# A change to a kernel

A Trainium2 kernel in Tile. Each change is traced through the code before it is run; then its result is given, and at the end why.

## The inputs

From the reference program:

~~~python
D_MODEL = 1024
BATCH = 1
SEQ = 256
DEPTH = 2
CONV_W = D_MODEL // 4
CONV_WIDTH = 31
DIFF_HEADS = 4
DIFF_HD = D_MODEL // 16
DIFF_VD = 2 * DIFF_HD
DN_HEADS = 4
DN_HD = D_MODEL // 16
DN_CONV = 5
DN_CHUNK = 64
Q_BLOCK = 128
ROPE_THETA = 10000.0
MIX_WIDTH = CONV_W + DIFF_HEADS * DIFF_VD + DN_HEADS * DN_HD
D_FF = 11 * D_MODEL // 4
N_EXPERTS = 8
TOP_K = 2
D_FF_EXPERT = 7 * D_MODEL // 2
N_DENSE = (DEPTH + 1) // 2
N_MOE = DEPTH // 2
DEEPNORM_ALPHA = (2 * DEPTH) ** 0.25
DEEPNORM_BETA = (8 * DEPTH) ** -0.25
LN_EPS = 1e-5
PROJ_SIZES = (2 * CONV_W,
              DIFF_HEADS * 2 * DIFF_HD,
              DIFF_HEADS * 2 * DIFF_HD,
              DIFF_HEADS * DIFF_VD,
              3 * DN_HEADS * DN_HD,
              DN_HEADS * DN_HD,
              2 * DN_HEADS,
              2 * DN_HEADS)
PROJ_DIM = sum(PROJ_SIZES)
DEPTH_2 = 1
GRID_W = 64
N_HEADS = 8
N_KV_HEADS = 2
HEAD_DIM = 64
GQA_GROUP = N_HEADS // N_KV_HEADS
LRU_BLOCKS = 8
LRU_C = 8.0
def setup_inputs(seed=0):
    out = dict(first_inputs(seed))
    for name, value in second_inputs(seed + 1).items():
        if name != "x":
            out[name + "_2"] = value
    return out
def setup_inputs(seed=0):
    import zlib
    import numpy as np
    out = dict(_drawn_inputs(seed))
    spreads = {}
    factors = {'conv_dw_b': 2.954,
     'conv_ln_g': 5.244,
     'conv_ln_b': 4.141,
     'diff_subln_g': 4.656,
     'dn_norm_g': 8.0,
     'norm1_g_2': 3.325,
     'q_norm_g_2': 25.804,
     'k_norm_g_2': 29.026,
     'ba_f_2': 64.0,
     'bx_f_2': 33.913,
     'ba_b_2': 64.0,
     'bx_b_2': 46.804,
     'norm2_g_2': 14.404,
     'up_conv_b_2': 29.499,
     'final_g_2': 7.941,
     'lru_conv_b_2': 7.78}
    for name, (base, spread) in spreads.items():
        noise = np.random.default_rng([zlib.crc32(name.encode()), seed]).standard_normal(out[name].shape)
        drawn = base * np.exp(spread * noise) if base else spread * noise
        out[name] = __import__('jax').numpy.asarray(drawn.astype(out[name].dtype))
    for name, factor in factors.items():
        out[name] = (out[name] * factor).astype(out[name].dtype)
    return out
~~~

## The kernel

This version passes the check below. Parts that the changes do not touch are left out, as marked.

~~~python
import math
from contextlib import ExitStack, nullcontext
import numpy as np
import concourse.bass as bass
import concourse.tile as tile
from concourse import mybir
from concourse._compat import with_exitstack
F32 = mybir.dt.float32
F32R = mybir.dt.float32r
I32 = mybir.dt.int32
AF = mybir.ActivationFunctionType
OP = mybir.AluOpType
AX = mybir.AxisListType
PSUM = bass.MemoryType.PSUM
S = 256
D = 1024
P = 128
ORDER = ("ddggddddcaadacgadadaacdadd", "ddggdcddddaagadaacaacdddad")
PATS = (("G", "G", "", "G", "VVG", "VG"), ("VG", "", "G", "G", "VG", "G"))
TAPS = 2
STEPS = "R mb E B3 RT ET bk kd qd szg rot0 rot1 vv pT qdT wT qkT Q2 oc".split()
ENGS = ("VVVGGVGVGGAAAAAAAAA", "VGVVVVVGGGAAAAAAVVA")
HOLD = (2, 2)
HOLD0 = 4
WARM = (6, 4, 14, 0)
WARM0 = 38
ORDER2 = "lllqqqqlqyylllqq"
PATS2 = ("VG", "G", "VG", "VG", "VVG")
WIDE = 192
FOLLOW = ((0, 1, 0, 1, 0, 1, 0), (1, 0, 1, 0, 1, 0, 1), (2, 3, 2, 3, 2, 3, 2), (1, 0, 1, 0, 1, 0, 1))
MORE = 3
KT = D // P
ALPHA = 4.0 ** 0.25
LN_EPS = 1e-5
UNIT = 4 * 272
CONST_COLS = {}
# ... lines 37 to 40 left out
    same = half[:, None] == half[None, :]
    m = np.arange(64)
    out = []
    def put(name, a):
        a = np.asarray(a, np.float32).reshape(P, -1)
        CONST_COLS[name] = (sum(x.shape[1] for x in out), a.shape[1])
        out.append(a)
# ... lines 48 to 84 left out
CONSTS = constants()
class K:
    def __init__(self, tc, ctx, a):
        self.tc, self.ctx, self.a = tc, ctx, a
        self.nc = tc.nc
        self.V, self.A, self.G, self.T = self.nc.vector, self.nc.scalar, self.nc.gpsimd, self.nc.tensor
        self.const = self.pool("const", 1)
        self.wp = self.pool("wp", 1)
        self.xp = self.pool("xp", 1)
        self.ps = ctx.enter_context(tc.tile_pool(name="ps", bufs=1, space=PSUM))
# ... lines 95 to 99 left out
        self.half_neg = self.const.tile([P, 1], F32, name="half_neg")
        self.G.memset(self.half_neg, -0.5)
        self.zero = self.const.tile([P, P], F32R, name="zero")
# ... lines 103 to 105 left out
    def pool(self, name, bufs):
        return self.ctx.enter_context(self.tc.tile_pool(name=name, bufs=bufs))
    def consts(self, pool, a, b, eng=None):
        self.n += 1
        t = pool.tile([P, b - a], F32, name=f"cst{a}_{self.n}")
        (eng or self.A).dma_start(t, self.a["cst"][:, a:b])
        self.cst.append((a, b, t))
    def c(self, name, pat=None, **kw):
        o, n = CONST_COLS[name]
        a, b, t = [x for x in self.cst if x[0] <= o < x[1]][-1]
        ap = t[:, o - a:o - a + n]
        return ap.rearrange(pat, **kw) if pat else ap
    def bank(self, tag="mm", bufs=None):
        self.n += 1
        bufs = bufs or 4
        return self.ps.tile([P, 512], F32, tag=tag, name=f"{tag}{self.n}", bufs=bufs)
    def load(self, ap, n=4096):
        src = self.raws[self.chunk % len(self.raws)]
        self.chunk += 1
        raw = src[0].tile([P, 4096], F32, tag="raw", name=f"raw{self.chunk}", bufs=src[1]) if isinstance(src, tuple) else src
        self.nc.sync.dma_start(raw[:, :n], ap)
        return raw
    def split(self, src, shape, H=None, L=None, eng=None):
        self.n += 1
        hold = None
        if H is None:
            a, b = shape
            if self.hold:
                eng, hold = self.hold.pop(0)
            H = self.wp.tile([P, UNIT], F32R, tag="wH", name=f"wH{self.n}", bufs=4)[:, :a * b].rearrange(
                "p (a b) -> p a b", a=a)
            L = self.wp.tile([P, UNIT], F32R, tag="wL", name=f"wL{self.n}", bufs=4)[:, :a * b].rearrange(
                "p (a b) -> p a b", a=a)
        self.A.copy(H, src)
        with self.tc.issue_after(hold.ins) if hold else nullcontext():
            (eng or self.V).tensor_tensor(L, src, H.bitcast(F32), OP.subtract)
        return H, L
    def mm3(self, out, lh, ll, rh, rl, start, stop):
        self.T.matmul(out, lhsT=lh, rhs=rh, start=start, stop=False)
        self.T.matmul(out, lhsT=lh, rhs=rl, start=False, stop=False)
        return self.T.matmul(out, lhsT=ll, rhs=rh, start=False, stop=stop)
    def transpose(self, out, in_):
        n = in_.shape[0]
        self.tlast = self.T.transpose(out, in_, self.c("ident")[:n, :n])
    def rsqrt(self, out, src, scale, eps):
        self.V.tensor_scalar(out, src, scale, eps, op0=OP.mult, op1=OP.add)
        n = out.shape[1]
        return self.G.tensor_tensor(out, out, self.half_neg.to_broadcast([P, n]), OP.pow)
    def to_T(self, xn, HT, LT, width=D, t=None, tag="mm"):
        m = min(4, width // P)
        if t is None:
            for t in range(2):
                self.to_T(xn[:, t], HT, LT, width, t, tag)
        else:
            for k in range(0, width // P, m):
# ... lines 161 to 164 left out
                o = (slice(None), slice(k, k + m), slice(t * P, (t + 1) * P))
                ca = self.A.copy(HT[o], v)
                last = self.V.tensor_tensor(LT[o], v, HT[o].bitcast(F32), OP.subtract)
            return last, ca
    def xT_tiles(self, name):
        return (self.xp.tile([P, KT, S], F32R, tag="xTH", name=name + "H", bufs=1),
                self.xp.tile([P, KT, S], F32R, tag="xTL", name=name + "L", bufs=1))
    def load_x(self, xT, xH, xL):
        for i in range(2):
            ks = slice(i * 4, i * 4 + 4)
            xf = self.load(xT[:, i * 1024:i * 1024 + 1024], 1024)[:, 0:1024].rearrange("p (k s) -> p k s", k=4)
            self.split(xf, None, xH[:, ks], xL[:, ks])
    def unit_eng(self, pat):
        self.un = getattr(self, "un", -1) + 1
        return self.G if pat and pat[self.un % len(pat)] == "G" else self.V
    def step(self, name):
        return {"V": self.V, "G": self.G, "A": self.A}[ENGS[self.layer][STEPS.index(name)]]
    def copy(self, name, out, in_):
        e = self.step(name)
        (e.copy if e is self.A else e.tensor_copy)(out, in_)
    def scale(self, name, out, in_, by):
        e = self.step(name)
        e.mul(out, in_, by) if e is self.A else e.tensor_scalar(out, in_, by, None, op0=OP.mult)
    def proj_T2(self, b, src, xH, xL, pat=None):
        for j in range(2):
            H, L = self.split(src[:, :, j * P:j * P + P], (KT, P), eng=self.unit_eng(pat))
            for k in range(KT):
                last = self.mm3(b[:, j * 256:j * 256 + 256], H[:, k], L[:, k], xH[:, k, :], xL[:, k, :], k == 0,
                                k == KT - 1)
        return last
    def proj_nat(self, outs, src, m, xH, xL, k0=0, first=0, last=KT - 1, pat=None):
        n, N = src.shape[1:]
        for j0 in range(0, n, m):
            H, L = self.split(src[:, j0:j0 + m], (m, N), eng=self.unit_eng(pat))
            for j in range(m):
                k = k0 + j0 + j
                for t in range(2):
                    xs = slice(t * P, (t + 1) * P)
                    self.mm3(outs[t], xH[:, k, xs], xL[:, k, xs], H[:, j], L[:, j], k == first, k == last)
    def layer_norm(self, r, t, g, b, add=None):
        V = self.V
# ... lines 206 to 219 left out
    def row(self, ap, tag="row", bufs=1):
        self.n += 1
        r = self.mp.tile([P, D], F32, tag=tag, name=f"row{self.n}", bufs=bufs)
        self.A.dma_start(r, ap.partition_broadcast(P))
        return r
    def add_norm(self, xn, t, acc, g, b):
        def add(n, r):
            self.V.scalar_tensor_tensor(r, r, ALPHA, acc[n], op0=OP.mult, op1=OP.add)
        return self.layer_norm(xn, t, g, b, add)
    def rms(self, xn, t, g, dst, add=None):
# ... lines 230 to 242 left out
    def warm(self, n, after=None):
        b = self.bank()
        z = self.zero[:, None, :].to_broadcast([P, 4, P])
        with self.tc.issue_after(after.ins) if after else nullcontext():
            for i in range(n):
                last = self.T.matmul(b.rearrange("p (a b) -> p a b", a=4), lhsT=self.zero, rhs=z, start=i == 0, stop=i == n - 1)
        return last
    def finish(self, xn, p, mm, HT, LT, after=None):
        if WARM[0]:
            self.warm(WARM[0], mm)
        for t in range(2):
            last, self.last = self.to_T(xn[:, t], HT, LT, t=t)
            if after:
                after(t)
            if t == 0 and mm and WARM[1]:
                self.warm(WARM[1], self.tlast)
        self.hold = [(self.G, p)] * HOLD[0] + [(self.V, last)] * HOLD[1]
    def softplus(self, x, out, tag):
        V = self.V
        ax, ex, z2 = (self.sm(list(x.shape), tag + c, 1) for c in "abc")
        V.scalar_tensor_tensor(ax, x, -1.0, x, op0=OP.mult, op1=OP.max)
        self.A.activation(ex, ax, AF.Exp, scale=-1.0)
        V.tensor_scalar(ax, ex, 2.0, None, op0=OP.add)
# ... lines 266 to 271 left out
        V.scalar_tensor_tensor(out, out, 1.0, ex, op0=OP.add, op1=OP.mult)
        V.tensor_scalar(ax, x, 0.0, None, op0=OP.max)
        V.scalar_tensor_tensor(out, out, 2.0, ax, op0=OP.mult, op1=OP.add)
    def sm(self, shape, tag, bufs=4):
        self.n += 1
        return self.mp.tile(shape, F32, tag="sm_" + tag, name=f"sm_{tag}{self.n}", bufs=bufs)
    def wk(self, cols, tag, bufs):
        self.n += 1
        return self.mp.tile([P, cols], F32, tag=tag, name=f"{tag}{self.n}", bufs=bufs)
    def mixer(self, layer, xn, xH, xL, after):
        V, A, G, T, a = self.V, self.A, self.G, self.T, self.a
# ... lines 283 to 285 left out
        def part(o, cols):
            r = self.load(w_in[P * o:P * (o + KT * cols)].rearrange("(p n) -> p n", p=P), KT * cols)
            return r[:, 0:KT * cols].rearrange("p (k f) -> p k f", k=KT)
# ... lines 289 to 294 left out
        pp = self.mp.tile([P, 98 + 512], F32, tag="pp", name=f"pp{layer}")
        dma(pp, a["mix_p"][layer])
        rows = self.mp.tile([P, 464], F32, tag="rows", name=f"rows{layer}")
# ... lines 298 to 302 left out
        else:
            rw = self.sm([P, KT, 8], "rw", 1)
            dma(rw, a["router"])
            self.rr = self.xp.tile([P, KT, 16], F32R, name="rr")
            A.copy(self.rr[:, :, 0:8], rw)
            G.tensor_tensor(self.rr[:, :, 8:16], rw, self.rr[:, :, 0:8].bitcast(F32), OP.subtract)
        def kz():
            kb = self.bank("acc")
            self.proj_T2(kb, rk, xH, xL)
            zb = [self.bank("acc"), self.bank("acc")]
            self.proj_nat([z[:, :272] for z in zb], rz, 4, xH, xL)
            return kb, zb
        def qv(i):
            b = self.bank()
            self.proj_T2(b, rqv[:, :, i * 256:i * 256 + 256], xH, xL, pat=PATS[layer][0])
            return b
# ... lines 319 to 325 left out
        held = None
        for g in ORDER[layer]:
            if g == "c" and held is not None:
                with self.tc.issue_after(held.ins):
                    next(gens[g], None)
            else:
                r = next(gens[g], None)
                if g == "a" and r is not None:
                    held = r
        for g in gens:
            assert next(gens[g], 0) == 0, g
        acc = [[self.bank("acc") for n in range(2)] for t in range(2)]
        wos = [self.load(a["w_o"][layer, n])[:, :4096].rearrange("p (k f) -> p k f", k=KT) for n in range(2)]
        for u in range(2):
            for n in range(2):
                self.proj_nat([acc[0][n], acc[1][n]], wos[n][:, u * 2:u * 2 + 2], 2, yH, yL, u * 2, pat=PATS[layer][5])
        HL = [(n, u * 2, self.split(wos[n][:, u * 2:u * 2 + 2], (2, 512), eng=self.unit_eng(PATS[layer][5])))
              for n in range(2) for u in (2, 3)]
        after = after()
        for t in range(2):
            ts = slice(t * P, (t + 1) * P)
            for n, k0, (H, L) in HL:
                for j in range(2):
                    k = k0 + j
                    mm = self.mm3(acc[t][n], yH[:, k, ts], yL[:, k, ts], H[:, j], L[:, j], False, k == KT - 1)
            after(t, acc[t], mm, yH, yL)
        return yH, yL
    def after_mixer(self, layer, xn):
        g, b = self.row(self.a["ln"][layer, 0], "s5"), self.row(self.a["ln"][layer, 1], "s2")
        def after(t, acc, mm, yH, yL):
            p = self.add_norm(xn, t, acc, g, b)
            if t == 1:
                self.finish(xn, p, mm, yH, yL, (lambda t: self.logits(t, yH, yL)) if layer == 1 else None)
        return after
    def gates(self, rows, shared):
        V, A, G, T = self.V, self.A, self.G, self.T
# ... lines 362 to 364 left out
        for t in range(2):
            V.tensor_copy(gb[:, t], zb[t][:, 256:272])
        dth = lambda ap: ap.rearrange("p d (t h) -> p d t h", t=2)
        beta, beth, xa, pz, g = (self.sm([P, 2, 8], t, 1) for t in ("beta", "beth", "xa", "pz", "g"))
        A.activation(dth(beth), gb[:, :, 0:8].rearrange("p t (d h) -> p d t h", d=2), AF.Tanh, scale=0.5)
        nega = self.sm([P, 8], "nega", 1)
        A.activation(nega, a_log, AF.Exp)
# ... lines 372 to 377 left out
        V.tensor_scalar(beta, beth, 1.0, 0.5, op0=OP.add, op1=OP.mult)
        V.tensor_scalar(beth, beta, 0.5, None, op0=OP.mult)
# ... lines 380 to 388 left out
        G.tensor_scalar(ng, norm_g, 0.5, None, op0=OP.mult)
        th = self.wk(512, "t512", 4)
        for t in range(2):
            ts = slice(t * 256, t * 256 + 256)
            A.activation(th[:, ts], zb[t][:, 0:256], AF.Tanh, scale=0.5)
            V.scalar_tensor_tensor(sz[:, ts], th[:, ts], 1.0, zb[t][:, 0:256], op0=OP.add, op1=OP.mult)
        r3 = sz.rearrange("p (r d) -> p r d", d=64)
        self.step("szg").tensor_tensor(r3, r3, ng[:, None, :].to_broadcast([P, 8, 64]), OP.mult)
        shared["sz"] = sz
    def spread(self, dst, eng, vec, mask):
        eng.tensor_tensor(dst.rearrange("p (d r m) -> p d r m", d=2, m=64),
                          vec[:, :, :, None].to_broadcast([P, 2, 8, 64]),
                          self.c(mask, "p (d m) -> p d m", d=2)[:, :, None, :].to_broadcast([P, 2, 8, 64]), OP.mult)
    def decay(self, dst, src, bd):
        bd = self.c(bd, "p (d c) -> p d c", d=2)
        for d in range(2):
            b = self.bank("acc")
            self.T.matmul(b, lhsT=bd[:, d], rhs=src[:, d * 512:d * 512 + 512], start=True, stop=True)
            self.A.activation(dst[:, d * 512:d * 512 + 512], b, AF.Exp)
    def deltanet(self, kz, qv, pp, rows, yH, yL, shared):
        V, A, G, T = self.V, self.A, self.G, self.T
# ... lines 410 to 413 left out
        def short(i, src):
            for j in range(2):
                sr, dst, jj = src[:, j * 256:j * 256 + 256], cq[:, i, j], 2 * i + j
                A.activation(dst, sr, AF.Copy, scale=cw[:, jj * 5 + 2:jj * 5 + 3])
                for tap in (0, 1, 3, 4):
                    off = tap - 2
                    lo, hi = max(0, -off), S - max(0, off)
                    V.scalar_tensor_tensor(dst[:, lo:hi], sr[:, lo + off:hi + off], cw[:, jj * 5 + tap:jj * 5 + tap + 1],
                                           dst[:, lo:hi], op0=OP.mult, op1=OP.add)
            th = self.wk(512, "t512", 4).rearrange("p (j s) -> p j s", j=2)
            A.activation(th, cq[:, i], AF.Tanh, scale=0.5)
            V.scalar_tensor_tensor(cq[:, i], th, 1.0, cq[:, i], op0=OP.add, op1=OP.mult)
        def natural(i):
            b = self.bank("acc")
            for t in range(2):
                for j in range(2):
                    self.transpose(b[:, t * 256 + j * P:t * 256 + j * P + P], cq[:, i, j, t * P:(t + 1) * P])
            return b
        qkn = self.slot("qkn").rearrange("p (i n) -> p i n", i=2)
        def unit(i, scale):
            b = natural(i)
            sq = self.wk(512, "t512", 4)
# ... lines 436 to 484 left out
        W = self.wk(512, "t512", 4)[:, 0:256].rearrange("p (i j) -> p i j", i=16)
# ... lines 486 to 490 left out
        def flip(out, src):
            fo, fs = out.rearrange("p i j -> p (i j)"), src.rearrange("p i j -> p (i j)")
            V.tensor_scalar(fo, fs, mf, None, op0=OP.mult)
            V.scalar_tensor_tensor(fo, fs[:, ::-1], mbk, fo, op0=OP.mult, op1=OP.add)
# ... lines 495 to 525 left out
        def padded(tag, src):
            t = self.slot(tag).rearrange("p (s m) -> p s m", m=64)
            A.activation(t[:, :, 0:32], src, AF.Copy, scale=sel32[:, 0:1])
            V.tensor_scalar(t[:, :, 32:64], src, sel32[:, 1:2], None, op0=OP.mult)
            return t
# ... lines 531 to 535 left out
        Q = self.wk(512, "t512", 4).rearrange("p (s m) -> p s m", m=32)
# ... lines 537 to 562 left out
        TT = self.slot("TT").rearrange("p (s m) -> p s m", m=64)
# ... lines 564 to 574 left out
        RT, ET = self.slot("RT"), self.slot("ET")
# ... lines 576 to 593 left out
        V.tensor_scalar(eG8, eG, 0.125, None, op0=OP.mult)
        def scaled(dst, nat, vec, eng=V):
            n = vec.shape[1]
            eng.tensor_tensor(dst.rearrange("p (d r n) -> p d r n", d=n, n=64),
                            nat.rearrange("p (r n) -> p r n", n=64)[:, None].to_broadcast([P, n, 8, 64]),
                            vec[:, :, :, None].to_broadcast([P, n, 8, 64]), OP.mult)
            return dst.rearrange("p (s m) -> p s m", m=64)
# ... lines 601 to 606 left out
        QK = ET.rearrange("p (s m) -> p s m", m=64)
# ... lines 608 to 610 left out
        for d in range(2):
            qd = scaled(self.wk(512, "t512", 4), qkn[:, 0], eG8[:, d:d + 1], self.step("qd"))
            b = self.bank("acc")
            for r in range(4):
                self.transpose(b[:, r * P:(r + 1) * P], qd[:, 2 * r:2 * r + 2].rearrange("p s m -> p (s m)"))
            self.copy("qdT", qdT[:, d * 512:d * 512 + 512], b)
        qdT = qdT.rearrange("p (d t e c) -> p d t e c", d=2, t=2, e=2)
        yield
        u, wT = self.slot("u").rearrange("p (s n) -> p s n", s=4), self.slot("wT")
        for d in range(2):
# ... lines 621 to 624 left out
            for h2 in range(2):
# ... lines 626 to 628 left out
                else:
                    A.copy(u[hv[h2], 1 - h2::2], src[:, ::-1])
        for h2 in range(2):
            hs = hv[h2]
            b = self.bank("acc")
            for d in range(2):
                for r in range(8):
                    o = (d * 4 + r // 2) * 64
                    T.matmul(b[hv[r % 2], o:o + 64], lhsT=bk[hs, d * 8 + r], rhs=TT[hs, d * 8 + r], start=True, stop=True)
            self.copy("wT", wT[:, h2 * 512:h2 * 512 + 512], b)
        wT = wT.rearrange("p (a d t e c) -> p a d t e c", a=2, d=2, t=2, e=2)
        yield
        o = [self.bank("acc"), self.bank("acc")]
        xb = [self.bank("acc"), self.bank("acc")]
        for b in o:
            T.matmul(b[:, 0:P], lhsT=self.zero, rhs=self.zero, start=True, stop=False)
        St = None
        for st in range(4):
            where = []
            for d in range(2):
                n = st if d == 0 else 3 - st
                where.append((n // 2, n % 2, hv[n % 2]))
            vnew = self.wk(256, "vnew", 1).rearrange("p (r e n) -> p r e n", r=2, e=2)
            us = u[:, st].rearrange("p (r e n) -> p r e n", r=2, e=2)
            if st:
                for e in range(2):
                    for d, (t, h2, hs) in enumerate(where):
                        for hp in range(2):
                            T.matmul(xb[e][hs, hp * 64:hp * 64 + 64], lhsT=wT[hv[e], h2, d, t, hp], rhs=St[hv[e], d, hp], start=True, stop=True)
                    V.tensor_tensor(vnew[:, :, e], us[:, :, e], xb[e][:, 0:128].rearrange("p (r n) -> p r n", r=2), OP.subtract)
            else:
                V.tensor_copy(vnew, us)
            if st < 3:
                Sn = self.wk(256, "S", 2).rearrange("p (d e n) -> p d e n", d=2, e=2)
                for d, (t, h2, hs) in enumerate(where):
                    if st:
                        V.tensor_tensor(Sn[:, d], St[:, d], dS[:, h2, d, t, :, None].to_broadcast([P, 2, 64]), OP.mult)
                    for h in range(4):
                        T.matmul(xb[h2][hv[h % 2], 128 + (h // 2) * 64:192 + (h // 2) * 64], lhsT=kd[hs, d * 8 + t * 4 + h],
                                 rhs=vnew[hs, h // 2, h % 2], start=True, stop=True)
                    sb = xb[h2][:, 128:256].rearrange("p (e n) -> p e n", e=2)
                    if st:
                        V.tensor_tensor(Sn[:, d], Sn[:, d], sb, OP.add)
# ... lines 672 to 684 left out
        sz = shared["sz"]
        r3 = lambda ap: ap.rearrange("p (r d) -> p r d", d=64)
        yield
        o4 = ob.rearrange("p (r e n) -> p e r n", e=2, n=64)
        b4 = lambda h2, ap: ap[hv[h2]].rearrange("p (x r n) -> p x r n", n=64, r=4)
        for h2 in range(2):
            self.copy("oc", o4[hv[h2], ::1 - 2 * h2], b4(h2, o[h2]))
        for h2 in range(2):
            d_ = o4[hv[h2], 1 - h2]
# ... lines 694 to 702 left out
    def slot(self, tag):
        share = {"R": "s0", "RT": "s6", "mb": "s2", "E": "s3", "ET": "s4", "qkn": "s5", "Bm": "s0", "TT": "s1", "Tp": "s7", "Qp": "s2",
                 "bv": "s2", "bk": "cq", "kd": "s6", "qdT": "s7", "u": "s0", "wT": "s3"}
        return self.wk(1024, share[tag], 1)
    def conv_branch(self, raw, xH, xL, pp, yH, yL, layer):
        V, A, G, T = self.V, self.A, self.G, self.T
        cb = []
        raw = raw()
        for u in range(2):
            b = self.bank()
            self.proj_T2(b, raw[:, :, u * 256:u * 256 + 256], xH, xL, pat=PATS[layer][4])
            cb.append(b.rearrange("p (j s) -> p j s", j=2))
        w, wb, g, lb = pp[:, 0:62], pp[:, 62:64], pp[:, 64:66], pp[:, 66:68]
        cv = lambda n=512: self.wk(n, "cv", 3).rearrange("p (j s) -> p j s", j=2)
        hg = self.sm([P, 4], "hg", 1)
        G.tensor_scalar(w, w, 0.5, None, op0=OP.mult)
        G.tensor_scalar(hg, pp[:, 64:68], 0.5, None, op0=OP.mult)
        pw = pp[:, 98:610].rearrange("p (k f) -> p k f", k=2)
        G.tensor_scalar(pw, pw, 0.5, None, op0=OP.mult)
        th = cv()
        A.activation(th, cb[1], AF.Tanh, scale=0.5)
        cp = cv(572)
        G.memset(cp, 0.0)
        V.scalar_tensor_tensor(cp[:, :, 15:271], th, 1.0, cb[0], op0=OP.add, op1=OP.mult)
        acc = cv()
        yield
        prod = self.wk(1024, "t32", 1).rearrange("p (k s) -> p k s", k=4)
        for j in range(2):
            tw = w[:, j * 31:j * 31 + 31]
            A.activation(acc[:, j], cp[:, j, 15:271], AF.Identity, scale=tw[:, 15:16], bias=wb[:, j:j + 1])
            if j < TAPS:
                for k in range(31):
                    if k != 15:
                        V.scalar_tensor_tensor(acc[:, j], cp[:, j, k:k + 256], tw[:, k:k + 1], acc[:, j], op0=OP.mult, op1=OP.add)
            else:
                for k0, n in ((0, 4), (4, 4), (8, 4), (12, 3), (16, 4), (20, 4), (24, 4), (28, 3)):
                    win = cp[:, j, k0:k0 + 256]
                    win = bass.AP(tensor=win.tensor, offset=win.offset, ap=[win.ap[0], [1, n], [1, 256]])
                    G.tensor_tensor(prod[:, :n], win, tw[:, k0:k0 + n, None].to_broadcast([P, n, 256]), OP.mult)
                    while n > 1:
                        h = n // 2
                        G.tensor_tensor(prod[:, :h], prod[:, :h], prod[:, n - h:n], OP.add)
                        n -= h
                    G.tensor_tensor(acc[:, j], acc[:, j], prod[:, 0], OP.add)
        yield
        b = self.bank()
        for j in range(2):
            T.matmul(b[:, 0:256], lhsT=self.c("ones"), rhs=acc[:, j], start=j == 0, stop=j == 1)
        V.scalar_tensor_tensor(acc, b[:, None, 0:256].to_broadcast([P, 2, 256]), -1.0 / 256, acc, op0=OP.mult, op1=OP.add)
        sq = cv()
        A.activation(sq, acc, AF.Square)
        for t in range(2):
            for j in range(2):
# ... lines 756 to 758 left out
        self.rsqrt(rs, rs, 1.0 / 256, LN_EPS)
        dg = self.wk(256, "cv", 3)
        for t in range(2):
            ts = slice(t * P, (t + 1) * P)
            V.tensor_scalar(dg[:, ts], self.c("ident"), rs[:, t:t + 1], None, op0=OP.mult)
            T.matmul(b[:, ts], lhsT=self.c("ones"), rhs=dg[:, ts], start=True, stop=True)
        V.tensor_tensor(acc, acc, b[:, None, 0:256].to_broadcast([P, 2, 256]), OP.mult)
        th, u = cv(), cv()
        for j in range(2):
            A.activation(th[:, j], acc[:, j], AF.Tanh, scale=hg[:, j:j + 1], bias=hg[:, 2 + j:3 + j])
            A.activation(u[:, j], acc[:, j], AF.Identity, scale=g[:, j:j + 1], bias=lb[:, j:j + 1])
        V.scalar_tensor_tensor(u, th, 1.0, u, op0=OP.add, op1=OP.mult)
        for f in range(2):
# ... lines 772 to 775 left out
    def diff_attention(self, raws, xH, xL, rows, lambda_init, yH, yL, layer):
        V, A, G, T = self.V, self.A, self.G, self.T
# ... lines 778 to 783 left out
        V.reduce_sum(l2, pr, axis=AX.X)
# ... lines 785 to 788 left out
        for i in range(2):
# ... lines 790 to 792 left out
            for t in range(2):
# ... lines 794 to 801 left out
                for h in range(4):
                    self.transpose(b[:, h * P:(h + 1) * P], t1[:, h * P:(h + 1) * P])
                self.copy(f"rot{i}", dst[:, :, t * P:(t + 1) * P], b.rearrange("p (h s) -> p h s", h=4))
            qkT.append(dst)
            yield
# ... lines 807 to 810 left out
        for t in range(2):
            self.copy("vv", v[:, t], bs[t])
        yield
        for t in range(2):
            for hp in range(2):
# ... lines 816 to 829 left out
                for h in range(2):
                    for m in range(2):
                        A.activation(pt[:, m, h], sh[m][:, h], AF.Exp, bias=mx[:, m, h:h + 1], scale=0.125,
                                     accum_out=sm[:, m, h:h + 1])
                rc, es = self.sm([P, 2], "arc"), self.sm([P, 2], "aes")
# ... lines 835 to 841 left out
                pT, ob = pt[:, 1], sb[1][:, 0:256]
                self.copy("pT", pT, sh[0])
                for h in range(2):
                    for k in range(2):
# ... lines 846 to 852 left out
                G.tensor_tensor(rs, rs, self.half_neg.to_broadcast([P, 2]), OP.pow)
                for h in range(2):
                    ds = slice(h * P, (h + 1) * P)
                    V.scalar_tensor_tensor(yd[:, ds], ob[:, ds], rs[:, h:h + 1], gs, op0=OP.mult, op1=OP.mult)
                    self.transpose(sb[0][:, ds], yd[:, ds])
                o = (slice(None), slice(4 + 2 * hp, 6 + 2 * hp), slice(t * P, (t + 1) * P))
                self.split(sb[0][:, 0:256].rearrange("p (k s) -> p k s", k=2), None, yH[o], yL[o])
        yield last
    def ffn_wide(self, xH, xL, chunks, post, after):
        acc = [[self.bank("acc") for n in range(2)] for t in range(2)]
        total = sum(c[0] for c in chunks) // 2
        units, pend = [], []
        def down(items, after=None):
            HL = [(i, j, hH, hL, self.split(src[:, j:j + 1], (1, D))) for hH, hL, src, i in items for j in range(2)]
            for t in range(2):
                ts = slice(t * P, (t + 1) * P)
                for n in range(2):
                    for i, j, hH, hL, (H, L) in HL:
                        ns = slice(n * 512, n * 512 + 512)
                        mm = self.mm3(acc[t][n], hH[:, j, ts], hL[:, j, ts], H[:, 0, ns], L[:, 0, ns],
                                 i == 0 and j == 0, i == total - 1 and j == 1)
                if after:
                    after(t, acc[t], mm)
        f0 = 0
        for nf, pa, pb, pd in chunks:
            cols = nf * P
            ra, rb, rd = (self.load(p, KT * cols) for p in (pa, pb, pd))
            ra, rb = (r[:, :KT * cols].rearrange("p (k f) -> p k f", k=KT) for r in (ra, rb))
            rd = rd[:, :KT * cols].rearrange("p (f d) -> p f d", d=D)
            for u in range(nf // 2):
                banks = []
                for r in (ra, rb):
                    b = self.bank()
                    self.proj_T2(b, r[:, :, u * 256:u * 256 + 256], xH, xL)
                    banks.append(b)
                h = post(banks[0], banks[1], f0 + 2 * u)
                self.n += 1
                hH = self.mp.tile([P, 2, S], F32R, tag="hH", name=f"hH{self.n}", bufs=2)
                hL = self.mp.tile([P, 2, S], F32R, tag="hL", name=f"hL{self.n}", bufs=2)
                self.split(h, None, hH, hL)
                units.append((hH, hL, rd[:, 2 * u:2 * u + 2], len(units)))
                if 1 < len(units) < total:
                    down(units[-2:-1])
            f0 += nf
        down(units[-2:], after)
    def swiglu(self, ba, bb, f):
        s = self.wk(512, "ff", 3)
        self.A.activation(s, ba, AF.Silu)
        self.V.tensor_tensor(s, s, bb, OP.mult)
        return s.rearrange("p (j s) -> p j s", j=2)
    def logits(self, t, xH, xL):
        if t == 0:
            self.lg = self.bank()
        bv = self.lg[:, t * 16:t * 16 + 16]
        ts = slice(t * P, (t + 1) * P)
        for k in range(KT):
            self.T.matmul(bv, lhsT=xH[:, k, ts], rhs=self.rr[:, k], start=k == 0, stop=False)
            last = self.T.matmul(bv, lhsT=xL[:, k, ts], rhs=self.rr[:, k], start=False, stop=k == KT - 1)
        if t == 1 and WARM[2]:
            self.warm(WARM[2], last)
    def route(self):
        V, A, G, T, a = self.V, self.A, self.G, self.T, self.a
        scratch, used = self.wk(1024, "rscr", 1), [0]
        def take(shape):
            n = math.prod(shape[1:])
            ap = scratch[:, used[0]:used[0] + n]
            used[0] += n
            names = "xyz"[:len(shape) - 1]
            return ap.rearrange(f"p ({' '.join(names)}) -> p {' '.join(names)}", **dict(zip(names, shape[1:])))
        self.consts(self.mp, CONST_COLS["split2"], CONSTS.shape[1])
        bv = self.lg[:, 0:32].rearrange("p (t e) -> p t e", t=2)
# ... lines 924 to 934 left out
        def pick(dst, src, mx):
            V.reduce_max(mx, src, axis=AX.X)
            V.tensor_tensor(eq, src, bc(mx), OP.is_equal)
            low = self.c("low8", "p (e f) -> p e f", e=8)
            for t in range(2):
                V.tensor_tensor(pr[:, t], eq[:, t, None, :].to_broadcast([P, 8, 8]), low, OP.mult)
            V.reduce_sum(dst, pr, axis=AX.X)
            V.scalar_tensor_tensor(dst, dst, 0.0, eq, op0=OP.is_equal, op1=OP.mult)
# ... lines 943 to 948 left out
        V.tensor_scalar(g1, e2, 1.0, None, op0=OP.add)
# ... lines 950 to 973 left out
        V.reduce_sum(rank, ahead, axis=AX.X)
        io = self.c("iota")
        R = ahead
        V.tensor_tensor(R, rank[:, None, :].to_broadcast([P, 7, 7]), io[:, 0:7, None].to_broadcast([P, 7, 7]), OP.is_equal)
        def by_rank(dst, src, n):
            for i in range(n):
                V.tensor_tensor(tie, R, src(i)[:, None, :].to_broadcast([P, 7, 7]), OP.mult)
                V.reduce_sum(dst(i), tie, axis=AX.X)
        ids, ns = take([P, 7]), take([P, 7])
        by_rank(lambda i: ids, lambda i: io[:, 1:8], 1)
        idi = self.xp.tile([P, 8], I32, name="idi")
        V.tensor_copy(idi[:, 0:7], ids)
        pl, cm = self.xp.tile([P, 2, 8], F32, name="pl"), s8("cm")
# ... lines 987 to 995 left out
        cmp_ = self.xp.tile([P, 2, 8, 2], F32R, name="combp")
# ... lines 997 to 999 left out
    def gather(self, xnH, xnL, pl, parts):
        V, A, T = self.V, self.A, self.T
        iota, got = self.c("iota"), []
        for narrow, r, slot0 in parts:
            self.n += 1
            oh = self.mp.tile([P, 2, P], F32R, tag="oh", name=f"oh{self.n}", bufs=6)
# ... lines 1006 to 1009 left out
            else:
                g = self.xp.tile([P, KT, S], F32R, tag="xTH", name=f"g{self.n}", bufs=1)
# ... lines 1012 to 1036 left out
    def scatter(self, got, cmp_, xacc, scale):
        V, A, T = self.V, self.A, self.T
        tile = lambda n, tag: self.mp.tile([P, n], F32R, tag=tag, name=f"{tag}{self.n}", bufs=1)
        half = [slice(n * 512, n * 512 + 512) for n in range(2)]
        todo = []
        for narrow, r, oh, x in got:
# ... lines 1043 to 1048 left out
            o = self.mp.tile([P, S], F32R, tag="ohT", name=f"ohT{self.n}", bufs=3)
# ... lines 1050 to 1076 left out
    def experts(self, jobs, steps, xnH, xnL, pl, cmp_, xacc, scale, between=None):
        V, A, T = self.V, self.A, self.T
        def side(out, lhsT, rhs, start, stop):
            n = rhs.shape[1] // 2
            for i in range(2):
                T.matmul(out[i * 64:i * 64 + 64], lhsT=lhsT, rhs=rhs[:, i * n:i * n + n], start=start, stop=stop)
        def down(c, hs, rd):
            rd = rd.rearrange("p (f d) -> p f d", d=D)
            for narrow, h in hs:
                acc = self.accs[narrow]
                for j in range(4):
                    ends = (c == 0 and j == 0, c == 6 and j == 3)
                    if narrow:
                        side(acc[0], h[:, j % 2, (j // 2) * 64:(j // 2) * 64 + 64], rd[:, j], *ends)
                    else:
                        H, L = self.split(rd[:, j:j + 1], (1, D))
                        for n in range(2):
                            ns = slice(n * 512, n * 512 + 512)
                            self.mm3(acc[n], h[0][:, j], h[1][:, j], H[:, 0, ns], L[:, 0, ns], *ends)
        got = {}
        def gather(n):
            j, c = steps[n]
            if c == 0:
                got[j] = self.gather(xnH, xnL, pl, jobs[j][1])
        def last():
            nonlocal scale
            (j, c), hs = pend
            rd, put = self.load(jobs[j][0](c, 2)), None
            if c == 6:
                put = self.scatter(got[j], cmp_, xacc, scale)
                scale = 1.0
                next(put)
            return c, hs, rd, put
        gather(0)
        pend, rest = None, None
        for n, (j, c) in enumerate(steps):
# ... lines 1113 to 1120 left out
            for i in range(2):
                raw = raws[i].rearrange("p (k f) -> p k f", k=KT)
                for narrow, x, b in banks:
                    for k in range(KT):
# ... lines 1125 to 1127 left out
                        else:
                            if k % 2 == 0:
                                H, L = self.split(raw[:, k:k + 2], (2, 512))
# ... lines 1131 to 1148 left out
            for narrow, s in ss:
# ... lines 1150 to 1153 left out
                if narrow:
                    h = self.mp.tile([P, 2, P], F32, tag="hN", name=f"hN{self.n}", bufs=1)
                    A.copy(h, v)
                else:
                    h = [self.mp.tile([P, 4, P], F32R, tag=t, name=f"{t}{self.n}", bufs=1) for t in ("hH", "hL")]
# ... lines 1159 to 1164 left out
        *lo, put = last()
        list(rest or ())
        down(*lo)
        list(put)
    def moe(self, xn):
        V, A, nc, a = self.V, self.A, self.nc, self.a
        w = a["moe"]
        self.raws, self.chunk = [(self.wp, 3)] * 3 + [(self.mp, MORE)] * MORE, 0
        xnH = self.mp.tile([P, 2, D], F32R, tag="xnH", name="xnH")
        xnL = self.mp.tile([P, 2, D], F32R, tag="xnL", name="xnL")
# ... lines 1175 to 1178 left out
        regs = {}
        def part(r):
            if r == 0:
                return lambda c, j: w[0, c, j]
            def ap(c, j):
                if r not in regs:
                    regs[r] = nc.sync.value_load(idi[0:1, r - 1:r], min_val=0, max_val=7)
                return w[bass.ds(regs[r], 1), c, j].rearrange("o p n -> (o p) n")
            return ap
        b = [self.bank("acc") for i in range(4)]
        self.accs = {0: b[0:2], 1: b[2:3], 2: b[3:4]}
        self.gx = self.xp.tile([P, KT, 4, 64], F32, tag="xTL", name="gx", bufs=1)
        self.slot64 = -1
        jobs = [(part(0), [(0, 0, 0)]), (part(2), [(0, 2, 0)]), (part(1), [(0, 1, 0), (1, 1, P)]), (part(3), [(0, 3, 0)])]
        narrow = [(j, c) for j in range(4, 8) for c in range(7)]
        jobs += [(part(r), [(2, r, 0)]) for r in range(4, 8)]
        steps = []
        for j, follow in enumerate(FOLLOW):
            for c, n in enumerate(follow):
# ... lines 1198 to 1213 left out
        h = self.mp.tile([P, 2, D], F32, tag="xnH", name="h1", bufs=1)
        mm = self.warm(WARM[3]) if WARM[3] else None
        for t in range(2):
            self.layer_norm(xn, t, g, b)
        for t in range(2):
            p, *_ = self.rms(xn, t, g2, h)
        xH, xL = self.xT_tiles("b2")
        self.finish(h, p, mm, xH, xL)
        return xH, xL, ahead
    def block2_loads(self, n0, n1):
        parts = {"l": [(0, 512)], "q": [(512, 512), (1024, 256)], "y": [(1280, 512)]}
        order = sorted(parts, key=ORDER2.index)
        raws = []
        for g in order:
            for o, n in parts[g]:
                if n0 <= len(raws) < n1:
                    r = self.load(self.a["w_in2"][P * KT * o:P * KT * (o + n)].rearrange("(p n) -> p n", p=P), KT * n)
                    raws.append((g, r[:, 0:KT * n].rearrange("p (k f) -> p k f", k=KT)))
                else:
                    raws.append((g, None))
        return [r for r in raws if r[1] is not None]
    def block2_in(self, xn, xH, xL, ahead):
        V, A, G, T, a = self.V, self.A, self.G, self.T, self.a
        lp = self.mp.tile([P, 44], F32, tag="lp", name="lp")
        A.dma_start(lp, a["lru_p"])
        gr = self.mp.tile([P, 128], F32, tag="gr", name="gr")
        A.dma_start(gr, a["qk_g"].partition_broadcast(P))
        self.consts(self.mp, CONST_COLS["split"], CONST_COLS["split2"])
        lw = self.mp.tile([P, 16, P], F32, tag="lw", name="lw")
# ... lines 1243 to 1247 left out
        gens = {
            "y": self.lru_gate(raws("y")[0], xH, xL, gy),
            "l": self.lru(raws("l")[0], xH, xL, yH, yL, lp, lw, gy),
            "q": self.gqa(*raws("q"), xH, xL, yH, yL, gr),
        }
        for g in ORDER2:
            next(gens[g], None)
        for g in gens:
            assert next(gens[g], 0) == 0, g
        acc = [[self.bank("acc") for n in range(2)] for t in range(2)]
        wos = [self.load(a["w_out2"][n])[:, :4096].rearrange("p (k f) -> p k f", k=KT) for n in range(2)]
        for k in (4, 6):
            for n in range(2):
                self.proj_nat([acc[0][n], acc[1][n]], wos[n][:, k:k + 2], 2, yH, yL, k, 4, -1)
        HL = [(n, k, self.split(wos[n][:, k:k + 2], (2, 512))) for n in range(2) for k in (0, 2)]
        h = self.wk(2048, "h2", 1).rearrange("p (t d) -> p t d", t=2)
        g, rms = self.row(a["rows2"][1]), []
        for t in range(2):
            ts = slice(t * P, (t + 1) * P)
            for n, k, (H, L) in HL:
                for j in range(2):
                    mm = self.mm3(acc[t][n], yH[:, k + j, ts], yL[:, k + j, ts], H[:, j], L[:, j], False, k + j == 3)
            rms.append(self.rms(xn, t, g, h, lambda n, r: V.tensor_tensor(r, r, acc[t][n], OP.add)))
            p = next(rms[t])
        for r in rms:
            list(r)
        self.finish(h, p, mm, yH, yL)
        return h, yH, yL
    def block2(self, xn, xH, xL, ahead):
        V, A, G, T, a = self.V, self.A, self.G, self.T, self.a
        h, xH, xL = self.block2_in(xn, xH, xL, ahead)
        up = self.mp.tile([P, 48 * 4], F32, tag="upp", name="upp")
        A.dma_start(up, a["up_p"])
        cw = up[:, 0:144].rearrange("p (f k) -> p f k", k=3)
        def post(bg, bv, f):
            outs = []
            for b, f0 in ((bg, f), (bv, f + 24)):
                s = self.wk(1024, "l4", 8)[:, 0:512]
                for j in range(2):
                    d, sr, fj = s[:, j * 256:j * 256 + 256], b[:, j * 256:j * 256 + 256], f0 + j
                    A.activation(d, sr, AF.Identity, scale=cw[:, fj, 1:2], bias=up[:, 144 + fj:145 + fj])
                    V.scalar_tensor_tensor(d[:, 1:], sr[:, :-1], cw[:, fj, 0:1], d[:, 1:], op0=OP.mult, op1=OP.add)
                    V.scalar_tensor_tensor(d[:, :-1], sr[:, 1:], cw[:, fj, 2:3], d[:, :-1], op0=OP.mult, op1=OP.add)
# ... lines 1291 to 1295 left out
        g, rms = self.row(a["rows2"][2]), []
        def after(t, acc, mm):
            rms.append(self.rms(xn, t, g, h, lambda n, r: V.tensor_tensor(r, r, acc[n], OP.add)))
            next(rms[t])
            if t == 1:
                for t in range(2):
                    for n in rms[t]:
                        self.nc.sync.dma_start(a["out"][t * P:(t + 1) * P, n], h[:, t, n])
        self.ffn_wide(xH, xL, [(4, f[c, 0], f[c, 1], f[c, 2]) for c in range(6)], post, after)
    def lru_gate(self, ry, xH, xL, gy):
        for u in range(2):
            b = self.bank("acc")
            self.proj_T2(b, ry[:, :, u * 256:u * 256 + 256], xH, xL, pat=PATS2[0])
            self.A.activation(gy[:, 2 * u:2 * u + 2], b.rearrange("p (j s) -> p j s", j=2), AF.Gelu_apprx_tanh)
            yield
    def lru(self, rx, xH, xL, yH, yL, lp, lw, gy):
        V, A, G, T, a = self.V, self.A, self.G, self.T, self.a
# ... lines 1313 to 1331 left out
        V.tensor_scalar(gh, gb, 0.5, None, op0=OP.mult)
# ... lines 1333 to 1363 left out
            G.tensor_tensor(sq, sq, ig, OP.mult) if PATS2[4][d:d + 1] == "G" else V.tensor_tensor(sq, sq, ig, OP.mult)
# ... lines 1365 to 1370 left out
        V.scalar_tensor_tensor(hs[0], hs[0], 0.5, gy, op0=OP.mult, op1=OP.mult)
        self.split(hs[0], None, yH[:, 4:8], yL[:, 4:8])
    def gqa(self, rq, rkv, xH, xL, yH, yL, gr):
        V, A, G, T, a = self.V, self.A, self.G, self.T, self.a
# ... lines 1375 to 1466 left out
def forward(ctx, tc, a):
# ... lines 1468 to 1470 left out
    xn = k.xp.tile([P, 2, D], F32, name="xn")
    lnr = a["ln"]
    for layer in range(2):
        with tc.tile_pool(name=f"mix{layer}", bufs=1, reuse_waits="tile") as k.mp:
            xH, xL = k.mixer(layer, xn, xH, xL, lambda: k.after_mixer(layer, xn))
        with tc.tile_pool(name=f"ffn{layer}", bufs=1, reuse_waits="tile") as k.mp:
            if layer == 0:
# ... lines 1478 to 1483 left out
                nH, nL = k.xT_tiles("l1")
                def after(t, acc, mm):
                    p = k.add_norm(xn, t, acc, g, b)
                    if t == 1:
                        k.finish(xn, p, mm, nH, nL)
# ... lines 1489 to 1492 left out
    with tc.tile_pool(name="b2", bufs=1, reuse_waits="tile") as k.mp:
        k.block2(xn, xH, xL, ahead)
def tiles(w, cols, groups=None):
    k, n = w.shape
    w = w.reshape(k // P, P, n).transpose(1, 0, 2)
    return [np.ascontiguousarray(w[:, :, o:o + m]).reshape(-1) for o, m in cols]
def chan(v):
    v = np.moveaxis(np.asarray(v), -1, 0)
    return np.moveaxis(v.reshape((v.shape[0] // P, P) + v.shape[1:]), 0, 1)
def pack(i):
# ... lines 1503 to 1524 left out
    out["ln"] = np.ascontiguousarray(np.stack([f["ln1_g"], f["ln1_b"], f["ln2_g"], f["ln2_b"]], 1))
    def gated(wa, wb, wd, nfs):
        parts, o = [], 0
        for nf in nfs:
            n = nf * P
            parts += tiles(wa[:, o:o + n], [(0, n)]) + tiles(wb[:, o:o + n], [(0, n)])
            parts.append(np.ascontiguousarray(wd[o:o + n].reshape(nf, P, D).transpose(1, 0, 2)).reshape(-1))
            o += n
        return np.concatenate(parts)
# ... lines 1534 to 1558 left out
def kernel(**inputs):
# ... lines 1560 to 1563 left out
    for name, v in pack(inputs).items():
        key = f"in_{name}_dram"
        arrays[key] = np.ascontiguousarray(v)
        a[name] = nc.dram_tensor(key, v.shape, mybir.dt.from_np(v.dtype), kind="ExternalInput").ap()
    a["out"] = nc.dram_tensor("out_0_dram", (S, D), F32, kind="ExternalOutput").ap()
# ... lines 1569 to 1574 left out
~~~

## The check

Each version is built for the chip and then run in the instruction-level simulator with its race detector on. The run must end, and the outputs must be finite and agree with the reference within bounds. A version can fail by a data race, a semaphore race, a deadlock, NaN or inf, wrong values, a read of memory that it has not written, or a refusal by the build. The simulator fills memory that was never written with NaN and refuses most reads of bytes that still belong to an earlier tile. Tile gives a tile its slot at its first write; tiles of one tag take their slots in the order in which the code first writes them, while other ready work may be reordered; a deadlock over slots is found when the kernel is built.

## Change 1, to the kernel above

~~~diff
--- before.py
+++ after.py
@@ -17,7 +17,6 @@
 P = 128
 ORDER = ("ddggddddcaadacgadadaacdadd", "ddggdcddddaagadaacaacdddad")
 PATS = (("G", "G", "", "G", "VVG", "VG"), ("VG", "", "G", "G", "VG", "G"))
-TAPS = 2
 STEPS = "R mb E B3 RT ET bk kd qd szg rot0 rot1 vv pT qdT wT qkT Q2 oc".split()
 ENGS = ("VVVGGVGVGGAAAAAAAAA", "VGVVVVVGGGAAAAAAVVA")
 HOLD = (2, 2)
@@ -117,8 +116,10 @@
         return ap.rearrange(pat, **kw) if pat else ap
     def bank(self, tag="mm", bufs=None):
         self.n += 1
-        bufs = bufs or 4
+        bufs = bufs or {"mm": 4, "acc": 3, "one": 1}[tag]
         return self.ps.tile([P, 512], F32, tag=tag, name=f"{tag}{self.n}", bufs=bufs)
+    def four(self):
+        return [self.bank(t) for t in ("acc", "acc", "acc", "one")]
     def load(self, ap, n=4096):
         src = self.raws[self.chunk % len(self.raws)]
         self.chunk += 1
@@ -334,7 +335,8 @@
                     held = r
         for g in gens:
             assert next(gens[g], 0) == 0, g
-        acc = [[self.bank("acc") for n in range(2)] for t in range(2)]
+        acc = self.four()
+        acc = [acc[0:2], acc[2:4]]
         wos = [self.load(a["w_o"][layer, n])[:, :4096].rearrange("p (k f) -> p k f", k=KT) for n in range(2)]
         for u in range(2):
             for n in range(2):
@@ -724,26 +726,15 @@
         cp = cv(572)
         G.memset(cp, 0.0)
         V.scalar_tensor_tensor(cp[:, :, 15:271], th, 1.0, cb[0], op0=OP.add, op1=OP.mult)
-        acc = cv()
-        yield
-        prod = self.wk(1024, "t32", 1).rearrange("p (k s) -> p k s", k=4)
+        acc, sums = cv(), self.bank("one").rearrange("p (j s) -> p j s", j=2)
+        yield
         for j in range(2):
             tw = w[:, j * 31:j * 31 + 31]
-            A.activation(acc[:, j], cp[:, j, 15:271], AF.Identity, scale=tw[:, 15:16], bias=wb[:, j:j + 1])
-            if j < TAPS:
-                for k in range(31):
-                    if k != 15:
-                        V.scalar_tensor_tensor(acc[:, j], cp[:, j, k:k + 256], tw[:, k:k + 1], acc[:, j], op0=OP.mult, op1=OP.add)
-            else:
-                for k0, n in ((0, 4), (4, 4), (8, 4), (12, 3), (16, 4), (20, 4), (24, 4), (28, 3)):
-                    win = cp[:, j, k0:k0 + 256]
-                    win = bass.AP(tensor=win.tensor, offset=win.offset, ap=[win.ap[0], [1, n], [1, 256]])
-                    G.tensor_tensor(prod[:, :n], win, tw[:, k0:k0 + n, None].to_broadcast([P, n, 256]), OP.mult)
-                    while n > 1:
-                        h = n // 2
-                        G.tensor_tensor(prod[:, :h], prod[:, :h], prod[:, n - h:n], OP.add)
-                        n -= h
-                    G.tensor_tensor(acc[:, j], acc[:, j], prod[:, 0], OP.add)
+            A.activation(sums[:, j], cp[:, j, 15:271], AF.Identity, scale=tw[:, 15:16], bias=wb[:, j:j + 1])
+            for k in range(31):
+                if k != 15:
+                    V.scalar_tensor_tensor(sums[:, j], cp[:, j, k:k + 256], tw[:, k:k + 1], sums[:, j], op0=OP.mult, op1=OP.add)
+            A.copy(acc[:, j], sums[:, j])
         yield
         b = self.bank()
         for j in range(2):
@@ -859,7 +850,8 @@
                 self.split(sb[0][:, 0:256].rearrange("p (k s) -> p k s", k=2), None, yH[o], yL[o])
         yield last
     def ffn_wide(self, xH, xL, chunks, post, after):
-        acc = [[self.bank("acc") for n in range(2)] for t in range(2)]
+        acc = self.four()
+        acc = [acc[0:2], acc[2:4]]
         total = sum(c[0] for c in chunks) // 2
         units, pend = [], []
         def down(items, after=None):
@@ -1185,7 +1177,7 @@
                     regs[r] = nc.sync.value_load(idi[0:1, r - 1:r], min_val=0, max_val=7)
                 return w[bass.ds(regs[r], 1), c, j].rearrange("o p n -> (o p) n")
             return ap
-        b = [self.bank("acc") for i in range(4)]
+        b = self.four()
         self.accs = {0: b[0:2], 1: b[2:3], 2: b[3:4]}
         self.gx = self.xp.tile([P, KT, 4, 64], F32, tag="xTL", name="gx", bufs=1)
         self.slot64 = -1
@@ -1254,7 +1246,8 @@
             next(gens[g], None)
         for g in gens:
             assert next(gens[g], 0) == 0, g
-        acc = [[self.bank("acc") for n in range(2)] for t in range(2)]
+        acc = self.four()
+        acc = [acc[0:2], acc[2:4]]
         wos = [self.load(a["w_out2"][n])[:, :4096].rearrange("p (k f) -> p k f", k=KT) for n in range(2)]
         for k in (4, 6):
             for n in range(2):
~~~

### Trace

1. The hunks in order:
 - `TAPS = 2` is deleted; its one printed reader is `if j < TAPS:` in `conv_branch`.
 - `bank` takes its default from `{"mm": 4, "acc": 3, "one": 1}[tag]` instead of 4, and `four()` is new: three tiles of tag "acc" and one of tag "one".
 - `mixer`: the output accumulators become `four()` split as `acc[0:2], acc[2:4]`.
 - `conv_branch`: a "one" bank `sums`, shape [P, 2, 256], holds the tap sums; `acc` (tag "cv") gets a copy of each half; `prod` (tag "t32") and the GpSimd branch go.
 - `ffn_wide`, `moe`, `block2_in`: accumulators from `four()`.

2. Bank total. Before, tags "mm" and "acc" had 4 slots each: 8 banks of 2 KiB. After, 4 + 3 + 1 = 8. A [P, 512] F32 tile is 2048 bytes, one bank. The pool fits the 8 banks per partition that the Trainium skill gives under PSUM.

3. `TAPS`. With `TAPS = 2` and `j` in 0, 1, the `else` branch never ran. Its deletion takes no executed work, and `prod` was never written on the executed path, so no wait leaves with it. The name has no remaining printed reader.

4. Shapes of `four()`. In `mixer`, `acc[0:2]` is a list of two tiles, so `acc[t][n]` and `[acc[0][n], acc[1][n]]` index as before. In `ffn_wide`, `acc[t][n]` and `after(t, acc[t], mm)` also match. In `moe`, `b[0:2]`, `b[2:3]`, `b[3:4]` work on the four-element list. In `block2_in`, `acc[t][n]` again matches. Closed by the list types.

5. Operands in `conv_branch`. `A.activation(sums[:, j], cp[:, j, 15:271], ...)` writes fp32 to PSUM from ScalarE, a 4-byte dtype, which the PSUM table allows. The taps on VectorE read `cp` (SBUF), a pointer scalar `tw[:, k:k + 1]` (SBUF) and `sums[:, j]` (PSUM): one PSUM tensor input, which is within VectorE's limit of one. Output is fp32 into PSUM. `A.copy(acc[:, j], sums[:, j])` reads PSUM and writes SBUF.

6. Does anyone read `sums` before it is written, or collide on its bank? For j = 0 the activation writes all 256 columns of half 0, then 30 taps (k = 0..14, 16..30) update them in place, then the copy reads. For j = 1 the activation writes columns 256..511 of the same bank while VectorE may still be on half 0. ScalarE and VectorE on one bank would collide, but Tile tracks PSUM by bank and serialises two engines on one tile. The accumulate uses no `has_written` bits, since no matmul writes `sums`. This closes.

7. Tag "one" lifetimes. In a layer, `sums` is last read by `A.copy(acc[:, 1], sums[:, 1])` in the "c" generator. `four()` in `mixer` comes after every generator has been exhausted in program order, so its "one" tile, first written by `proj_nat`, follows a released `sums`. The released copy depends on nothing in that accumulator. No cycle here.

8. Tag "cv" order. First writes were `th`, `cp`, `acc` with 3 slots; they are still `th`, `cp`, `acc`, with `acc` now first written by the copy. Then `sq` needs `th`'s slot, which is free after `cp` is formed. Unchanged in order.

9. The remaining users of "acc" now share three slots. Does any printed place hold four at once? In `kz` there are `kb` and two `zb`: three, which just fits. `decay` and `natural` take one at a time on printed lines. In `deltanet`, untouched by the diff, stands `o = [self.bank("acc"), self.bank("acc")]` and then `xb = [self.bank("acc"), self.bank("acc")]`: four tiles.

10. First writes of these four. `for b in o:` runs `T.matmul(b[:, 0:P], lhsT=self.zero, rhs=self.zero, start=True, stop=False)`, so o[0] and o[1] take two slots. At st = 0: d = 0 gives n = 0, where = (0, 0, hv[0]); d = 1 gives n = 3, where = (1, 1, hv[1]). In `if st < 3`, the matmuls go to `xb[h2]`: d = 0 writes xb[0], the third slot; d = 1 writes xb[1], which needs a fourth.

11. Which of the three could free a slot first? xb[0] is used again at st = 1: `T.matmul(xb[e]...)` for e = 0 and 1, and VectorE reads `xb[e][:, 0:128]`; these go on to st = 3. At st = 1 the matmul operand is `St[hv[e], d, hp]` for both d. The d = 1 half of that state comes from `sb = xb[h2][:, 128:256]` with h2 = 1 at st = 0, which is xb[1]. So xb[0]'s release waits, through the state, for xb[1]'s first write, and that write waits for xb[0]'s slot or an o slot.

12. Can o[0] or o[1] be released sooner? The visible last use is `self.copy("oc", o4[hv[h2], ::1 - 2 * h2], b4(h2, o[h2]))`, after the st loop, along with the `d_` lines, which are partly left out. The matmuls that add into `o` are in the left-out lines 672 to 684. The printed opening matmul has `stop=False` and only clears columns 0..127, while the copy reads through `b4` a view of r = 4 blocks of 64 for each x, so other writes into `o` must exist. They sit inside the st loop, whose later trips need the state. The release of o[0] is thus behind st = 3, behind xb[1].

13. Could the scheduler reorder its way out? Other ready work may move, but the tiles of one tag are first written in code order, and every path that frees one of the three slots runs through xb[1]. Middle trip st = 2 and last trip st = 3 both read `xb[1]` for e = 1, so no trip avoids it. The wait closes on itself: xb[1] → slot → release of o[0], o[1] or xb[0] → state from xb[1].

14. Does another line give `deltanet` a larger count? `bank("acc")` there passes no `bufs`, so `bufs or {...}[tag]` yields 3. The `four()` helper, which would have spread four tiles over "acc" and "one", is not called there. In the old code the default was 4 and all four tiles fitted, which is consistent with that version passing.

15. Places not decided: `gqa`, `diff_attention` and `scatter` have left-out lines that may hold "acc" banks too; nothing is concluded about them.

16. Weighing. The conv change itself is legal and ordered, and the total of 8 banks holds. The cut of "acc" to three leaves `deltanet` with four live tiles in the first layer, on every schedule. This is a slot cycle, found at the build as a deadlock, ahead of any run-time value. The forecast is a deadlock.

Verdict before the run: it deadlocks (chance of passing: 3 in 100).

### Result

The version deadlocked.

~~~text
DeadlockException: Deadlock detected!
Tile raw13_1953 (needed by I-1954, InstDMACopy from kernel.py::127) is waiting for a slot of tag 'raw' of pool 'wp' (bufs=3); all of that tag's slots are held by raw10_1735, raw11_1737, raw12_1951.
Tile wH211_1803 (needed by I-1805, InstTensorCopy from kernel.py::140) is waiting for a slot of tag 'wH' of pool 'wp' (bufs=4); all of that tag's slots are held by wH207_1739, wH208_1755, wH209_1771, wH210_1787.
Tile acc190_1577 (needed by I-1588, InstMatmult from kernel.py::669) is waiting for a slot of tag 'acc' of pool 'ps' (bufs=3); all of that tag's slots are held by acc187_1574, acc188_1575, acc189_1576.
If the tiles on a line above must be live at the same time, raise bufs= for their tag or give some of them another tag.
  line 1563, in kernel: with tile.TileContext(nc) as tc:
~~~

## Trying a fix

Steps 9 to 13 found it: acc187_1574 and acc188_1575 are `o`, acc189_1576 is `xb[0]`, and acc190_1577 is `xb[1]`, refused at line 669 with bufs=3. The raw13_1953 and wH211_1803 lines are likely work queued behind it. `deltanet` needs the four banks of `four()`.

~~~diff
--- before.py
+++ after.py
@@ -641,6 +641,6 @@
         wT = wT.rearrange("p (a d t e c) -> p a d t e c", a=2, d=2, t=2, e=2)
         yield
-        o = [self.bank("acc"), self.bank("acc")]
-        xb = [self.bank("acc"), self.bank("acc")]
+        o = self.four()
+        o, xb = o[0:2], o[2:4]
         for b in o:
             T.matmul(b[:, 0:P], lhsT=self.zero, rhs=self.zero, start=True, stop=False)
~~~

`xb[1]` now takes the "one" bank, so `o` and `xb[0]` fit the three "acc" slots and the total stays at 8 banks. The bank is shared with `sums`, which is written and last read within one step of `conv_branch`; neither user needs the other's data, so one can wait for the other. The main risk is a second shortage in left-out lines, such as `lru`, which once had four "acc" slots. A pass is more likely than not. Chance of passing: 70 in 100.

The patched version passed the check.

The pass confirms that no other place, left-out users such as `lru` included, needs a fourth "acc" slot; the forecast could only guess at those. The patch cures the fault for the check, and the patched version was not run on a chip. It gives up some freedom to overlap: `xb[1]` and `sums` now share the one "one" bank, so one waits for the other. The conv change stays whole, and no printed line calls for another mend.

## Why change 1 failed

The rule that decides the case is that tiles of one tag that must be live together may not exceed its slots; the message states it, and the code gives the counts. Before the change the default of four slots in `bank` protected the untouched lines of `deltanet`, which pass no `bufs`.

On a chip. The build stops while the instructions are being ordered, so no program exists and nothing reaches a chip.

The trace in hindsight. Steps 9 to 14 decided it.

Step 12 says that the opening matmul "only clears columns 0..127". It writes only those columns; by the Trainium skill's page on PSUM, a matmul that starts a group clears the written bits of the whole 2 KiB bank, in the quadrants that it writes. The verdict does not rest on this. Step 12 also inferred later writes into `o` from left-out lines; the message shows that both `o` banks were still held.

Step 15 left places open. The pass of the patched version settles that they need no further "acc" slot, and that the new `sums` code passes the simulator.

To carry over. When the slot count of a shared tag is lowered, count the tiles of that tag live together in every user, including untouched functions such as `deltanet` that rely on the default.
